# A change to a kernel

A Trainium2 kernel in raw Bass. Each change is traced through the code before it is run; then its result is given, and at the end why.

## The inputs

From the reference program:

~~~python
D_MODEL = 1024
BATCH = 1
SEQ = 256
DEPTH = 2
GRID_W = 64
N_MIXERS = 2
NORM_EPS = 1e-6
ROPE_THETA = 10000.0
RET_HEADS = 4
RET_DK = 256
RET_DV = 512
RET_QK = RET_HEADS * RET_DK
RET_V = RET_HEADS * RET_DV
RET_CHUNK = 128
ATT_HEADS = 8
ATT_KV_HEADS = 2
ATT_HD = 128
ATT_GROUP = ATT_HEADS // ATT_KV_HEADS
ATT_Q = ATT_HEADS * ATT_HD
ATT_KV = ATT_KV_HEADS * ATT_HD
Q_BLOCK = 128
D_FF = 2816
N_EXPERTS = 8
TOP_K = 2
D_FF_EXPERT = 3584
kernel_name = 'hybrid_retention_gqa_moe_adaln_encoder'
_drawn_inputs = setup_inputs
def setup_inputs(seed: int = 0) -> dict:
    key = jax.random.key(seed)
    ks = iter(jax.random.split(key, 40))
    D = D_MODEL
    def nrm(shape, scale):
        return jax.random.normal(next(ks), shape, jnp.float32) * scale
    def gain(n):
        return 1.0 + nrm((n,), 0.02)
    a = 5.0 + jnp.arange(RET_HEADS, dtype=jnp.float32)
    base_logit = jnp.log(2.0 ** a - 1.0)
    inp = {}
    inp['x'] = nrm((BATCH, SEQ, D), 1.0)
    inp['c'] = nrm((BATCH, D), 1.0)
    inp['l0_ada_w'] = nrm((D, 6 * D), 0.5 * D ** -0.5)
    inp['l0_ada_b'] = nrm((6 * D,), 0.01)
    inp['l0_norm1_g'] = gain(D)
    inp['l0_norm2_g'] = gain(D)
    inp['l0_ret_w_in'] = nrm((D, 2 * RET_QK + 2 * RET_V), D ** -0.5)
    inp['l0_ret_decay_logit'] = base_logit[None, :] + nrm((2, RET_HEADS), 0.01)
    inp['l0_ret_gn_g'] = gain(RET_V)
    inp['l0_ret_w_out'] = nrm((RET_V, D), RET_V ** -0.5)
    inp['l0_ffn_w_gate'] = nrm((D, D_FF), D ** -0.5)
    inp['l0_ffn_w_up'] = nrm((D, D_FF), D ** -0.5)
    inp['l0_ffn_w_down'] = nrm((D_FF, D), D_FF ** -0.5)
    inp['l1_ada_w'] = nrm((D, 6 * D), 0.5 * D ** -0.5)
    inp['l1_ada_b'] = nrm((6 * D,), 0.01)
    inp['l1_norm1_g'] = gain(D)
    inp['l1_norm2_g'] = gain(D)
    inp['l1_attn_w_qkv'] = nrm((D, ATT_Q + 2 * ATT_KV), D ** -0.5)
    inp['l1_attn_q_norm_g'] = gain(ATT_HD)
    inp['l1_attn_k_norm_g'] = gain(ATT_HD)
    inp['l1_attn_w_out'] = nrm((ATT_Q, D), ATT_Q ** -0.5)
    inp['l1_moe_w_router'] = nrm((D, N_EXPERTS), D ** -0.5)
    inp['l1_moe_b_router'] = nrm((N_EXPERTS,), 0.01)
    inp['l1_moe_w_gate'] = nrm((N_EXPERTS, D, D_FF_EXPERT), D ** -0.5)
    inp['l1_moe_w_up'] = nrm((N_EXPERTS, D, D_FF_EXPERT), D ** -0.5)
    inp['l1_moe_w_down'] = nrm((N_EXPERTS, D_FF_EXPERT, D), D_FF_EXPERT ** -0.5)
    inp['final_ada_w'] = nrm((D, 2 * D), 0.5 * D ** -0.5)
    inp['final_ada_b'] = nrm((2 * D,), 0.01)
    inp['final_norm_g'] = gain(D)
    return inp
def setup_inputs(seed=0):
    import zlib
    import numpy as np
    out = dict(_drawn_inputs(seed))
    spreads = {}
    factors = {'l0_ada_b': 3.97,
     'l0_norm1_g': 5.802,
     'l0_norm2_g': 5.995,
     'l0_ret_gn_g': 6.686,
     'l1_ada_b': 4.733,
     'l1_norm1_g': 8.0,
     'l1_norm2_g': 18.632,
     'l1_attn_q_norm_g': 8.0,
     'l1_attn_k_norm_g': 8.0,
     'l1_moe_b_router': 29.209,
     'final_ada_b': 4.39,
     'final_norm_g': 7.756}
    for name, (base, spread) in spreads.items():
        noise = np.random.default_rng([zlib.crc32(name.encode()), seed]).standard_normal(out[name].shape)
        drawn = base * np.exp(spread * noise) if base else spread * noise
        out[name] = jnp.asarray(drawn.astype(out[name].dtype))
    for name, factor in factors.items():
        out[name] = (out[name] * factor).astype(out[name].dtype)
    return out
~~~

## The kernel

This version passes the check below. Parts that the changes do not touch are left out, as marked.

~~~python
from contextlib import ExitStack
import numpy as np
import concourse.bass as bass
from concourse import mybir
P = 128
D = 1024
SEQ = 256
TT = SEQ // P
KT = D // P
GRID_W = 64
RH, RDK, RDV = 4, 256, 512
RQK, RV = RH * RDK, RH * RDV
W_IN = 2 * RQK + 2 * RV
AH, AKV, AHD = 8, 2, 128
# ... lines 15 to 35 left out
N_FF = FF // FCH
# ... lines 37 to 44 left out
U_MOE = U_AOUT + 2 * (D // CB)
# ... lines 46 to 49 left out
SLOTS = 128
NOWHERE = 4096
N_TAB = 16
AC = 512
AK = KT // 2
A_IN = 8
A_FIN = A_IN
A_L1 = A_FIN + 4
A_FF = A_L1
A_AT = A_FF + N_FF - 1
A_END = A_AT + 2
# ... lines 61 to 63 left out
C_EPS = C_ONE + P
# ... lines 65 to 98 left out
def encoder(nc, x, l0_ada_w, l0_ada_b, l0_norm2_g, l0_ret_w_in, l0_ret_decay_logit,
# ... lines 100 to 104 left out
    with ctx:
# ... lines 106 to 120 left out
        ada_w = sb("ada_w", [2, AK, AC])
        xT0 = at("xT0", [AK, SEQ], ada_at)
        ada_b = sb("ada_b", [AC])
        ada_acc = sb("ada_acc", [2, AC])
# ... lines 125 to 144 left out
        warm = sb("warm", [8])
# ... lines 146 to 171 left out
        finrow = at("finrow", [AC], R + 62 * KW)
# ... lines 173 to 193 left out
        qtab = at("qtab", [2, TT, AHD], R + 62 * KW)
        ahs = at("ahs", [TT, 4, 10], R + 60 * KW)
        asm = at("asm", [AH, 4, TT], R + 61 * KW)
        hg_hi = at("hg_hi", [KT, SLOTS], R, F32R)
        hg_lo = at("hg_lo", [KT, SLOTS], R + 4 * KW, F32R)
        moe = at("moe", [TT, D], R + 8 * KW)
        hh = at("hh", [TT, D], R + 16 * KW, F32R)
        hl = at("hl", [TT, D], R + 24 * KW, F32R)
# ... lines 202 to 234 left out
        bank = ctx.enter_context(nc.psum_tensor("bank", [P, 8, 512], F32))
# ... lines 236 to 242 left out
        eps = cst[:, C_EPS:C_EPS + 1]
# ... lines 244 to 246 left out
        w_used = sem("w_used")
# ... lines 248 to 319 left out
        arope = sem("arope")
# ... lines 321 to 343 left out
        gath = sem("gath")
        hg_hi_done = sem("hg_hi_done")
        hg_lo_done = sem("hg_lo_done")
# ... lines 347 to 404 left out
        def _(sp):
            sp.sem_inc(w_used, RING)
# ... lines 407 to 418 left out
            def load(b, src, more=0):
                sp.wait_ge(w_used, b + more + 1)
# ... lines 421 to 424 left out
            def load_pair(b, k0, cols, more=0):
                sp.wait_ge(w_used, b + more + 1)
# ... lines 427 to 429 left out
            def load_ada(c, half, w, bias, col, more=0):
                sp.wait_ge(a_free[half], c + 1 + more)
                sp.dma_start(ada_w[:, half], rows(w)[:, AK * half:AK * half + AK, bass.ds(col, AC)]).then_inc(a_load[half], 16)
                if half == 0:
                    sp.dma_start(ada_b[0:1, :], bias.unsqueeze(0)[:, bass.ds(col, AC)]).then_inc(a_load[half], 16)
# ... lines 435 to 459 left out
            for u in range(4, 2 * N_IN):
                load_in(u)
                for a in ((u - 6,) if 6 <= u < 8 else (u - 8,) if 10 <= u else ()):
                    load_ada(a // 2, a % 2, l0_ada_w, l0_ada_b, 2 * D + (a // 2) * AC)
# ... lines 464 to 466 left out
            def load_fin(i):
                load_ada(A_FIN + i // 2, i % 2, final_ada_w, final_ada_b, (i // 2) * AC)
# ... lines 469 to 494 left out
            load_ada(A_FF + 1, 0, l1_ada_w, l1_ada_b, AC)
            with sp.Fori(0, (N_FF - 1) // 2 - 1) as it:
                for q in range(2, 4):
                    load_dense(it, q)
                    load_ada(A_FF + q - 1, 1, l1_ada_w, l1_ada_b, it * (2 * AC) + (q - 1) * AC, it * 2)
                    load_ada(A_FF + q, 0, l1_ada_w, l1_ada_b, it * (2 * AC) + q * AC, it * 2)
            load(U_QKV - 1, fd_v[:, 2 * (N_FF - 1):2 * N_FF, :])
            for k in range(6):
                if k == 3:
                    load_ada(A_AT - 1, 1, l1_ada_w, l1_ada_b, (A_AT - 1 - A_L1) * AC)
# ... lines 505 to 525 left out
            for half in range(2):
                load_ada(A_AT, half, l1_ada_w, l1_ada_b, (A_AT - A_L1) * AC)
            chunks(0, 0, 1, 4)
            load_ada(A_AT + 1, 0, l1_ada_w, l1_ada_b, (A_AT + 1 - A_L1) * AC)
            chunks(0, 0, 4, 5)
            load_ada(A_AT + 1, 1, l1_ada_w, l1_ada_b, (A_AT + 1 - A_L1) * AC)
# ... lines 532 to 544 left out
        def _(pool):
# ... lines 546 to 593 left out
            for n, tab in ((1, ktab), (0, qtab)):
# ... lines 595 to 649 left out
            for t in range(TT):
                for r, dst_ap in enumerate((moe[:, t, :], ysec[t][:, :])):
                    pool.wait_ge(w_used, m + (RING + U_END - 36 + 6 * (2 * t + r)))
# ... lines 653 to 659 left out
        def _(act):
# ... lines 661 to 665 left out
            def high(b, more=0, occ=0):
                act.wait_ge(w_load[b % RING], 32 * (b // RING + 1) + occ * 32)
                if b not in (U_FF + 1, U_QKV + 1):
                    act.wait_ge(w_used, RING + b - HRING + 1 + more)
                nc.scalar.copy(hi_of(b), stage[:, b % RING, :]).then_inc(hi_done, 1)
            def ada_take(c, dst_ap, more=0):
                act.wait_ge(a_sum, 2 + c + 1 + more)
                nc.scalar.copy(dst_ap, bank[:, 3, :]).then_inc(a_out, 1)
            def mod_at(col):
                return mods[:, :, :, :].rearrange("p a b d -> p (a b d)")[:, bass.ds(col, AC)]
            def norm(s, after=(0, 0), tiles=(0, 1)):
                if s != 3 and tiles[0] == 0:
                    nc.scalar.activation(warm[:, s:s + 1], eps, ACT.Sqrt)
# ... lines 679 to 684 left out
                for i, t in enumerate(tiles):
                    act.wait_ge(s_link, n_link[0] - len(tiles) + 1 + i)
                    nc.scalar.activation(root[:, t:t + 1], ssq[:, t:t + 1], ACT.Sqrt, scale=1.0 / D, bias=eps).then_inc(root_done, 1)
# ... lines 688 to 696 left out
            nc.scalar.activation(warm[:, 0:1], eps, ACT.Sqrt)
            for t in range(TT):
# ... lines 699 to 703 left out
                nc.scalar.activation(root[:, t:t + 1], ssq[:, t:t + 1], ACT.Sqrt, scale=1.0 / D, bias=eps).then_inc(root_done, 1)
# ... lines 705 to 719 left out
            def take_chunk(cc):
                act.wait_ge(w_used, RING + U_RET + in_ends(cc) + 1)
# ... lines 722 to 736 left out
            def decay(h):
                act.wait_ge(arg_done, h + 1)
                nc.scalar.activation(dec[:, h], dec[:, h], ACT.Exp, scale=-1.0).then_inc(dec_done, 1)
# ... lines 740 to 747 left out
            for u in range(4, 2 * N_IN + 1):
# ... lines 749 to 752 left out
                if u == 11:
                    ada_take(0, mod_at(2 * D))
                if u >= 14 and u % 2 == 0:
                    c = (u - 12) // 2
                    ada_take(c, mod_at(2 * D + c * AC))
                if u == 6:
                    act.wait_ge(aux_in, 48)
                    link(nc.scalar.activation(decexp[:, :], declog[:, :], ACT.Exp, scale=-1.0))
# ... lines 761 to 768 left out
            nc.scalar.activation(warm[:, 4:5], eps, ACT.Sqrt)
            q_take(1)
            k_take(1)
            def g_roots(h):
                act.wait_ge(mv_done, h + 1)
                i = slice(2 * h, 2 * h + 2)
                nc.scalar.activation(groot[:, i], gmv[:, i, 1], ACT.Sqrt, bias=eps).then_inc(groot_done, 1)
# ... lines 776 to 785 left out
            ada_take(A_IN - 1, mod_at(2 * D + (A_IN - 1) * AC))
# ... lines 787 to 806 left out
            def fin_take(a):
                if a:
                    act.wait_ge(row_out, 16 * a)
                ada_take(A_FIN + a, finrow[:, :])
                act.wait_ge(a_out, 1 + A_FIN + a + 1)
                act.dma_start(fin_dram[0:1, a * AC:(a + 1) * AC], finrow[0:1, :]).then_inc(row_out, 16)
# ... lines 813 to 823 left out
            nc.scalar.activation(warm[:, 1:2], eps, ACT.Sqrt)
            for t in range(TT):
                half_square(t, 0)
                link(nc.scalar.activation(gstat[:, 4 + t, 0:1], gstat[:, t, 0:1], ACT.Identity, scale=1.0 / D, bias=eps))
# ... lines 828 to 831 left out
            def f_silu_step(cc):
                act.wait_ge(w_used, RING + U_FF + 2 if isinstance(cc, int) and cc == 0 else cc * 3 + (RING + U_FF + 1))
# ... lines 834 to 838 left out
            def f_chunk(it, q, pair):
# ... lines 840 to 844 left out
                if pair:
                    ada_take(A_FF + q - 2, mod_at(it * (2 * AC) + (q - 2) * AC), it * 2)
# ... lines 847 to 859 left out
            ada_take(A_AT - 2, mod_at((A_AT - 2 - A_L1) * AC))
# ... lines 861 to 865 left out
            def head_roots(i):
                act.wait_ge(hsum, i + 1)
                hd = slice(AH, AH + AKV) if i == 0 else slice(4 * i - 4, 4 * i)
                nc.scalar.activation(ahs[:, :, 1, hd], ahs[:, :, 0, hd], ACT.Sqrt, scale=1.0 / AHD, bias=eps).then_inc(hroot, 1)
            def aq_take(i):
                act.wait_ge(aq_tr, i + 1)
                dst_ap = akT[:, :, :] if i == 0 else aqT[:, 2 * i - 2:2 * i, :]
                nc.scalar.copy(dst_ap, bank[:, AQ_BANK[i], :].rearrange("p (k n) -> p k n", k=2)).then_inc(aq_out, 1)
            def soft(h):
# ... lines 875 to 877 left out
                for t in range(TT):
                    ins = nc.scalar.activation(prob[:, h % 2, t, :], bank[:, 4 + h % 2, t * SEQ:(t + 1) * SEQ], ACT.Exp,
# ... lines 880 to 888 left out
                act.wait_ge(at_o, h + 1)
                nc.scalar.copy(oT_hi[:, h, :], bank[:, O_BANK[h], 0:SEQ]).then_inc(o_hi, 1)
            def high_o(k):
                b = U_AOUT + k
                act.wait_ge(w_load[b % RING], 32 * (b // RING + 1))
                nc.scalar.copy(hi_o(k), stage[:, b % RING, :]).then_inc(hi_done, 1)
            def qkv_copy(i):
                n = QKV_ORDER[i]
                act.wait_ge(w_used, RING + U_QKV + 2 * i + 2)
                for t in range(TT):
                    nc.scalar.copy(qkv[:, t, n * CB:(n + 1) * CB], bank[:, QKV_BANK[i][t], :]).then_inc(qkv_out, 1)
            def qkv_squares(i):
                if i:
                    act.wait_ge(hsum, i)
                cols = AKV * AHD if i == 0 else 4 * AHD
                for t in range(TT):
                    nc.scalar.activation(asq[:, t, 0:cols], bank[:, QKV_BANK[i][t], 0:cols], ACT.Square).then_inc(sq_done, 1)
            high(U_QKV + 3)
            qkv_copy(0)
            qkv_squares(0)
            high(U_QKV + 4)
            head_roots(0)
            high(U_QKV + 5)
            high_o(0)
            high_o(1)
            qkv_copy(1)
            aq_take(0)
            qkv_squares(1)
            aq_take(1)
# ... lines 918 to 927 stand in the diff
            qkv_copy(2)
            for h in range(AH):
                pT_take(h)
                if h == 0:
# ... lines 932 to 939 stand in the diff
                    act.wait_ge(r_in, 32)
                    nc.scalar.copy(wr_hl[:, :, 0:E], wr[:, :, :]).then_inc(r_w, 1)
                if h == AH - 2:
                    high_o(3)
            nc.scalar.activation(warm[:, 3:4], eps, ACT.Sqrt)
            o_take(AH - 1)
            def copy_rows(t):
                act.wait_ge(h_ready, 2 * 3 + t + 1)
                act.dma_start(h_dram[t * P:(t + 1) * P, :], hs[:, t, :]).then_inc(hrow_out, 16)
                nc.scalar.copy(hh[:, t, :], hs[:, t, :]).then_inc(hh_done, 1)
            def high_e(b, more=0, occ=0):
                act.wait_ge(w_load[b % RING], 32 * (b // RING + 1) + occ * 32)
                nc.scalar.copy(hi_e(b), stage[:, b % RING, :]).then_inc(hi_done, 1)
            high_e(U_MOE)
            norm(3, (10, 12), (0,))
            copy_rows(0)
            high_T(3, (0,))
            norm(3, (10, 12), (1,))
            high_T(3, (1,))
            copy_rows(1)
            act.wait_ge(w_used, RING + U_AOUT + 4)
            high_e(U_MOE + 1)
            high_e(U_MOE + 2)
            act.wait_ge(r_d, 1)
            nc.scalar.activation(rsm[:, :, 5, 0:1], rsm[:, :, 4, 0:1], ACT.Exp).then_inc(r_e, 1)
            high_e(U_MOE + 3)
            act.wait_ge(hl_done, 2)
            act.wait_ge(hrow_out, 32)
            high_e(U_MOE + 4)
            def take_gathered(w):
                act.wait_ge(gath, w * 2 + 1)
                nc.scalar.copy(hg_hi[:, :, :], bank[:, 6:8, :].rearrange("p b (k n) -> p (b k) n", k=4)).then_inc(hg_hi_done, 1)
            def take_rows(w):
                act.wait_ge(g_tr, w + 1)
                act.wait_ge(w_used, w * UNITS_ITEM + (RING + U_MOE - 4))
                nc.scalar.copy(hg_hi[:, :, :], bank[:, 6:8, :].rearrange("p b (k n) -> p (b k) n", k=4)).then_inc(hg_hi_done, 1)
# ... lines 976 to 983 left out
            def e_silu_step(n, used):
                act.wait_ge(w_used, used)
# ... lines 986 to 994 left out
            def take_out(w, used):
                act.wait_ge(w_used, used)
# ... lines 997 to 1020 left out
            for j in range(2, N_EC - 1):
                chunk(U_MOE - 2 + 6 * j, j, 0, 0)
                if j > 3:
                    ada_take(A_AT + j - 4, mod_at((A_AT + j - 4 - A_L1) * AC))
# ... lines 1025 to 1067 left out
        def _(dve):
# ... lines 1069 to 1125 left out
            def residual(s, order, used):
                m = mods[:, s % 2, 2]
                for (n, t, src), u in zip(order, used):
# ... lines 1129 to 1131 left out
                    else:
                        dve.wait_ge(w_used, RING + u)
# ... lines 1134 to 1308 left out
            dve.wait_ge(w_used, RING + U_FF - 1)
# ... lines 1310 to 1319 left out
            dve.wait_ge(w_used, RING + U_FF)
# ... lines 1321 to 1328 left out
            def f_low_act(cc, dst=faT_lo, part=faT_hi):
                dve.wait_ge(f_hi, cc + 1)
                nc.vector.tensor_tensor(dst[:, :, :], bank[:, 2, :].rearrange("p (k n) -> p k n", k=2),
                                        part[:, :, :].bitcast(F32), ALU.subtract).then_inc(f_lo, 1)
# ... lines 1333 to 1357 left out
            scale(2, A_L1 + 4)
            f_units(last, 1)
            ada(A_AT - 2, 1)
# ... lines 1361 to 1369 left out
            for t in range(TT):
                for n in range(2):
                    if t and n:
                        dve.wait_ge(w_used, RING + U_QKV)
# ... lines 1374 to 1407 left out
            def head_rope(first, m, tab, ready):
                dve.wait_ge(qkv_out, ready)
                dve.wait_ge(tab_done, 8)
                x = qkv[:, :, first * AHD:(first + m) * AHD]
                xh = x.rearrange("p t (h d) -> p t h d", h=m)
                part = slice(first // 2 % 2 * 2 * AHD, (first // 2 % 2 * 2 + m) * AHD)
                c, sn = apc[:, :, part], aps[:, :, part]
                for z, j in ((c, 0), (sn, 1)):
                    ins = nc.vector.tensor_tensor(z.rearrange("p t (h d) -> p t h d", h=m), xh,
                                                  tab[:, j, :, :].unsqueeze(2).to_broadcast([P, TT, m, AHD]), ALU.mult)
                link(ins)
                x, c, sn = (z.rearrange("p t (g s i) -> p t g s i", s=2, i=32) for z in (x, c, sn))
                nc.vector.tensor_tensor(x[:, :, :, 0, :], c[:, :, :, 0, :], sn[:, :, :, 1, :], ALU.subtract)
                return nc.vector.tensor_tensor(x[:, :, :, 1, :], c[:, :, :, 1, :], sn[:, :, :, 0, :], ALU.add)
# ... lines 1422 to 1433 left out
            for k in range(2):
                ada_step(A_AT - 1, k)
            low(U_QKV + 3)
            for k in range(2, 5):
                ada_step(A_AT - 1, k)
            link(head_rope(AH, AKV, ktab, TT))
# ... lines 1440 to 1443 left out
            nc.vector.tensor_tensor(kx, kx, ahs[:, :, 2, AH:AH + AKV].unsqueeze(3).to_broadcast([P, TT, AKV, AHD]),
                                    ALU.mult).then_inc(arope, 1)
            low(U_QKV + 5)
            for k in range(5, KT):
                ada_step(A_AT - 1, k)
            head_rope(0, 2, qtab, 2 * TT).then_inc(arope, 1)
            head_rope(2, 2, qtab, 2 * TT).then_inc(arope, 1)
            head_sums(1)
            low_o(0)
            head_scales(1)
            def row_max(h):
                dve.wait_ge(at_sc, h + 1)
                link(nc.vector.tensor_reduce(asm[:, h, 0, :], bank[:, 4 + h % 2, :].rearrange("p (t n) -> p t n", t=TT),
                                             AX.X, ALU.max))
                nc.vector.scalar_tensor_tensor(out=asm[:, h, 1, :], in0=asm[:, h, 0, :], scalar=-1.0,
                                               in1=ahs[:, :, 3, h], op0=ALU.mult, op1=ALU.mult).then_inc(at_max, 1)
            def row_norm(h):
                dve.wait_ge(at_exp, 2 * h + 2)
                link(nc.vector.reciprocal(asm[:, h, 3, :], asm[:, h, 2, :]))
                for t in range(TT):
                    p = prob[:, h % 2, t, :]
                    nc.vector.tensor_scalar(p, p, asm[:, h, 3, t:t + 1], None, ALU.mult).then_inc(at_norm, 1)
            def o_low(h):
                dve.wait_ge(o_hi, h + 1)
                nc.vector.tensor_tensor(oT_lo[:, h, :], bank[:, O_BANK[h], 0:SEQ], oT_hi[:, h, :].bitcast(F32),
                                        ALU.subtract).then_inc(o_lo, 1)
            row_max(0)
            row_max(1)
            low_o(1)
            row_norm(0)
            row_norm(1)
            row_max(2)
            head_sums(2)
            row_max(3)
# ... lines 1478 to 1487 stand in the diff
                row_norm(h + 2)
                o_low(h)
            scale(3, A_AT)
            low_o(2)
            row_norm(7)
            o_low(5)
            dve.wait_ge(r_w, 1)
            nc.vector.tensor_tensor(wr_hl[:, :, E:2 * E], wr[:, :, :], wr_hl[:, :, 0:E].bitcast(F32), ALU.subtract).then_inc(r_w, 1)
            low_o(3)
            o_low(6)
            o_low(7)
            def residual_tile(t):
                m = mods[:, 0, 2]
                for n in range(2):
                    cols = slice(n * CB, (n + 1) * CB)
                    if t == 0:
                        dve.wait_ge(ao_done, n + 1)
                    else:
                        dve.wait_ge(w_used, RING + U_AOUT + 3 + n)
                    link(nc.vector.tensor_tensor(hs[:, t, cols], bank[:, 2 * n + t, :], m[:, cols], ALU.mult))
                    nc.vector.tensor_tensor(xs[:, t, cols], xs[:, t, cols], hs[:, t, cols], ALU.add).then_inc(resid, 1)
            def norm_tile(s, t, after):
                m = mods[:, s % 2]
                dve.wait_ge(scale_done, s + 1)
                dve.wait_ge(resid, after)
                link(nc.vector.tensor_tensor(hs[:, t, :], xs[:, t, :], m[:, 1, :], ALU.mult))
                dve.wait_ge(root_done, 2 * s + t + 1)
                link(nc.vector.reciprocal(rstd[:, t:t + 1], root[:, t:t + 1]))
                nc.vector.scalar_tensor_tensor(out=hs[:, t, :], in0=hs[:, t, :], scalar=rstd[:, t:t + 1],
                                               in1=m[:, 0, :], op0=ALU.mult, op1=ALU.add).then_inc(h_ready, 1)
            def rows_low(t):
                dve.wait_ge(hh_done, t + 1)
                nc.vector.tensor_tensor(hl[:, t, :], hs[:, t, :], hh[:, t, :].bitcast(F32), ALU.subtract).then_inc(hl_done, 1)
# ... lines 1521 to 1534 left out
            link(nc.vector.tensor_tensor(both, bank[:, 0:2, E:2 * E], both, ALU.add))
            for step in range(4):
                for t in range(TT):
                    r = rsm[:, t]
                    if step == 0:
                        ins = nc.vector.max(r[:, 1, :], r[:, 0, :])
                    if step == 1:
                        ins = nc.vector.max_index(ridx[:, t, :], r[:, 1, :], r[:, 0, :])
                    if step == 2:
                        ins = nc.vector.tensor_copy(r[:, 2, :], ridx[:, t, :])
                    if step == 3:
                        nc.vector.tensor_scalar(r[:, 6, :], io8, r[:, 2, 0:1], None, ALU.is_equal)
                        ins = nc.vector.tensor_scalar(r[:, 7, :], io8, r[:, 2, 1:2], None, ALU.is_equal)
                link(ins)
            nc.vector.tensor_tensor(rsm[:, :, 8, :], rsm[:, :, 6, :], rsm[:, :, 7, :], ALU.add).then_inc(r_sel, 1)
            nc.vector.tensor_tensor(rsm[:, :, 4, 0:1], rsm[:, :, 1, 1:2], rsm[:, :, 1, 0:1], ALU.subtract).then_inc(r_d, 1)
            rows_low(1)
            dve.wait_ge(r_rank, 1)
            dve.wait_ge(r_sel, 1)
            ranks = bank[:, 2, 0:16].rearrange("p (t e) -> p t e", t=TT)
            link(nc.vector.scalar_tensor_tensor(out=rsm[:, :, 3, :], in0=ranks, scalar=1000.0,
                                                in1=rsm[:, :, 8, :], op0=ALU.add, op1=ALU.mult))
            link(nc.vector.tensor_scalar(pos[:, :, 0:E], rsm[:, :, 3, :], -1000.0, None, ALU.add))
            nc.vector.tensor_scalar(pos[:, :, E:2 * E], rsm[:, :, 3, :], -1000.0 - SLOTS, None, ALU.add)
            for t in range(TT):
                ins = nc.vector.tensor_scalar(pick[:, t, :], iota, pos[:, t, 0:1], None, ALU.is_equal)
            ins.then_inc(pick_done, 1)
            def choose(tile, col):
                for t in range(TT):
                    ins = nc.vector.tensor_scalar(tile[:, t, :], iota, pos[:, t, col], None, ALU.is_equal)
                return ins
            def low_gathered(w):
                dve.wait_ge(gath, w * 2 + 2)
                nc.vector.tensor_copy(hg_lo[:, :, :], bank[:, 0:2, :].rearrange("p b (k n) -> p (b k) n", k=4)).then_inc(hg_lo_done, 1)
            def e_mul(n, used):
                dve.wait_ge(w_used, used)
                dve.wait_ge(e_silu, n + 1)
                nc.vector.tensor_tensor(eact[:, :], bank[:, 1, :], esil[:, :], ALU.mult).then_inc(e_act, 1)
            def low_rows(w):
                dve.wait_ge(hg_hi_done, w + 1)
                nc.vector.tensor_tensor(hg_lo[:, :, :], bank[:, 6:8, :].rearrange("p b (k n) -> p (b k) n", k=4),
                                        hg_hi[:, :, :].bitcast(F32), ALU.subtract).then_inc(hg_lo_done, 1)
            def e_low_act(n, dst=eaT_lo, part=eaT_hi):
                dve.wait_ge(e_hi, n + 1)
                nc.vector.tensor_tensor(dst[:, :, :], bank[:, 2, :].rearrange("p (k n) -> p k n", k=4),
                                        part[:, :, :].bitcast(F32), ALU.subtract).then_inc(e_lo, 1)
            low_e(U_MOE + 1)
            low_gathered(0)
            low_e(U_MOE + 2)
            low_e(U_MOE + 3)
            q0 = slice(0, 1)
            link(nc.vector.tensor_scalar(rflag[q0, 0, :], bank[q0, 2, 16:24], float(SLOTS), None, ALU.is_gt))
            link(nc.vector.tensor_scalar(rflag[q0, 1, :], cst[q0, C_IOTA:C_IOTA + 8], -1.0, float(N_TAB), ALU.mult, ALU.add))
            link(nc.vector.tensor_tensor(rflag[q0, 2, :], rflag[q0, 0, :], rflag[q0, 1, :], ALU.mult))
            link(nc.vector.max(rflag[q0, 3, :], rflag[q0, 2, :]))
            link(nc.vector.tensor_copy(rtab[q0, 0:E], cst[q0, C_IOTA:C_IOTA + E]))
            link(nc.vector.tensor_copy(rtab[q0, N_TAB:N_TAB + E], cst[q0, C_IOTA:C_IOTA + E]))
            link(nc.vector.tensor_scalar(rtab[q0, E:N_TAB], rflag[q0, 3, :], -1.0, float(N_TAB), ALU.mult, ALU.add))
            link(nc.vector.tensor_scalar(rtab[q0, E:N_TAB], rtab[q0, E:N_TAB], float(E - 1), None, ALU.min))
            link(nc.vector.tensor_scalar(rtab[q0, N_TAB + E:2 * N_TAB], rtab[q0, E:N_TAB], float(E), None, ALU.add))
            link(nc.vector.tensor_reduce(rtab[q0, 2 * N_TAB + 1:2 * N_TAB + 2], rflag[q0, 0, :], AX.X, ALU.add))
            link(nc.vector.tensor_scalar(rtab[q0, 2 * N_TAB:2 * N_TAB + 1], rtab[q0, 2 * N_TAB + 1:2 * N_TAB + 2], float(E), None, ALU.add))
            nc.vector.tensor_copy(meta[q0, 0:2 * N_TAB + 2], rtab[q0, 0:2 * N_TAB + 2]).then_inc(r_meta, 1)
            def weigh_down(n):
                dve.wait_ge(dn_part, n + 1)
                cols = slice(n * CB, (n + 1) * CB)
                nc.vector.scalar_tensor_tensor(out=dnw[n][:, :], in0=bank[:, 4 + n, :], scalar=ix[:, 30:31],
# ... lines 1602 to 1642 left out
            for j in range(2, N_EC - 1):
                b, i = U_MOE - 2 + 6 * j, 4 * (j - 2)
                low_e(b)
                ada_step(A_AT + (i) // KT, (i) % KT)
                e_mul(j - 1, RING + b - 2)
                low_e(b + 1)
                ada_step(A_AT + (i + 1) // KT, (i + 1) % KT)
                low_e(b + 2)
                low_e(b + 3)
                ada_step(A_AT + (i + 2) // KT, (i + 2) % KT)
                e_low_act(j - 1)
                low_e(b + 4)
                ada_step(A_AT + (i + 3) // KT, (i + 3) % KT)
# ... lines 1656 to 1720 left out
        def _(pe):
            mm = nc.tensor.matmul
            def ada_sum(c, more=0):
                pe.wait_ge(a_acc, c + 1 + more)
                pe.wait_ge(a_out, c + 1 + more)
                mm(bank[:, 3, :], ones, ada_acc[:, c % 2, :], start=True, stop=True).then_inc(a_sum, 1)
            def keep_busy(n, b):
                for _ in range(n):
                    mm(bank[:, b, 0:P], ones, ident, start=True, stop=True)
# ... lines 1730 to 1740 left out
            def three(dst_ap, a_hi, a_lo, w_hi, w_lo, first, last):
                mm(dst_ap, a_hi, w_hi, start=first, stop=False)
                mm(dst_ap, a_hi, w_lo, start=False, stop=False)
                return mm(dst_ap, a_lo, w_hi, start=False, stop=last)
# ... lines 1745 to 1749 left out
            def product(b, more, nk, k0, lhs_hi, lhs_lo, dsts, first, last, hT_from=None, tell=False, each=None, between=None):
                h, l = unit(b, nk, more)
                for t, dst_ap in enumerate(dsts):
# ... lines 1753 to 1756 left out
                    for k in range(nk):
# ... lines 1758 to 1760 left out
                        ins = three(dst_ap, lhs_hi[:, k0 + k, tok], lhs_lo[:, k0 + k, tok], h[:, k, :], l[:, k, :],
# ... lines 1762 to 1764 left out
                ins.then_inc(w_used, 1)
            pe.wait_ge(const_in, 16)
            def sum_pre(half):
                pe.wait_ge(p_acc, half + 1)
                for j in range(2 * AK):
                    ins = mm(bank[:, COL_BANK[half], j:j + 1], pre_sum(half)[:, j // AK, (j % AK) * P:(j % AK + 1) * P],
# ... lines 1771 to 1798 left out
            keep_busy(8, 0)
            turn_x()
            keep_busy(24, 0)
            sum_pre(0)
            keep_busy(8, 0)
# ... lines 1804 to 1814 left out
            def scores(h):
# ... lines 1816 to 1819 left out
                for jt in range(TT):
                    for k in range(2):
                        ins = mm(bank[:, 6, jt * SEQ:(jt + 1) * SEQ], rqk[h][:, 1, k, jt * P:(jt + 1) * P],
                                 rqk[h][:, 0, k, :], start=(k == 0), stop=(k == 1))
                ins.then_inc(sc_done, 1)
            def values(h):
# ... lines 1826 to 1829 left out
                for t in range(TT):
                    for jt in range(TT):
                        ins = mm(bank[:, (7, 2)[t], :], dec[:, h, jt * SEQ + t * P:jt * SEQ + (t + 1) * P],
# ... lines 1833 to 1842 left out
            def out_half(i, t):
# ... lines 1844 to 1847 left out
                for k in range(4):
                    ins = three(bank[:, OUT[n][t], :], yT_hi[:, 4 * kg + k, tok], yT_lo[:, 4 * kg + k, tok], h[:, k, :], l[:, k, :],
                                kg == 0 and k == 0, kg == 3 and k == 3)
                if t:
                    ins.then_inc(w_used, 1)
# ... lines 1853 to 1902 left out
            def f_down(b, more, cc, first, last, lhs=(faT_hi, faT_lo), between=None):
                pe.wait_ge(f_lo, cc + 1)
                h, l = unit(b, 2, more)
                for t in range(TT):
                    if t and between is not None:
                        between()
                    for n in range(2):
                        for k in range(2):
                            tok, cols = slice(t * P, (t + 1) * P), slice(n * CB, (n + 1) * CB)
                            ins = three(bank[:, 4 + 2 * t + n, :], lhs[0][:, k, tok], lhs[1][:, k, tok],
# ... lines 1913 to 1915 left out
                ins.then_inc(w_used, 1)
            turn(1, (0,), 0)
            for t in range(TT):
                for j in range(2):
# ... lines 1920 to 1922 left out
                    for k in range(4):
                        if t == 0 and j == 1 and k == 3:
                            turn(1, (1,), 0)
                        ins = three(bank[:, t, :], hT_hi[:, 4 * j + k, tok], hT_lo[:, 4 * j + k, tok], h[:, k, :], l[:, k, :],
                                    j == 0 and k == 0, j == 1 and k == 3)
                    if t:
                        ins.then_inc(w_used, 1)
# ... lines 1930 to 1943 left out
            f_chunk(U_QKV - 7, 0, N_FF - 2, False, A_AT - 3)
            f_gate_up(U_QKV - 4, 0, N_FF - 1)
            f_down(U_QKV - 2, 0, N_FF - 2, False, False, between=lambda: f_turn(N_FF - 1))
            ada_sum(A_AT - 2)
# ... lines 1948 to 1952 left out
            def qkv_half(k, t, between=None):
                i, kg = k // 2, k % 2
                h, l = unit(U_QKV + k, 4)
                tok = slice(t * P, (t + 1) * P)
                for j in range(4):
                    if j == 3 and between is not None:
                        between()
                    ins = three(bank[:, QKV_BANK[i][t], :], hT_hi[:, 4 * kg + j, tok], hT_lo[:, 4 * kg + j, tok],
                                h[:, j, :], l[:, j, :], kg == 0 and j == 0, kg == 1 and j == 3)
                if t == TT - 1:
                    ins.then_inc(w_used, 1)
            def aq_turn(i):
                pe.wait_ge(arope, i + 1)
                for k in range(2):
                    for t in range(TT):
                        hd = AH + k if i == 0 else 2 * i - 2 + k
                        ins = nc.tensor.transpose(bank[:, AQ_BANK[i], k * SEQ + t * P:k * SEQ + (t + 1) * P],
                                                  qkv[:, t, hd * AHD:(hd + 1) * AHD], ident)
                ins.then_inc(aq_tr, 1)
            def a_scores(h):
                if h >= 2:
                    pe.wait_ge(at_exp, 2 * h - 2)
                for t in range(TT):
                    ins = mm(bank[:, 4 + h % 2, t * SEQ:(t + 1) * SEQ], aqT[:, h, t * P:(t + 1) * P],
# ... lines 1977 to 1986 left out
                ins.then_inc(at_tr, 1)
            def a_values(h):
                pe.wait_ge(at_pT, h + 1)
                if h >= 2:
                    pe.wait_ge(o_lo, h - 1)
                vo = (AH + AKV + h // (AH // AKV)) * AHD
                for k in range(TT):
                    ins = mm(bank[:, O_BANK[h], 0:SEQ], qkv[:, k, vo:vo + AHD], probT[:, h % 2, k, :],
                             start=(k == 0), stop=(k == TT - 1))
                ins.then_inc(at_o, 1)
            def ao_unit(k, t):
                kg, n = k // 2, k % 2
                pe.wait_ge(lo_done, U_AOUT + k + 1)
                h = hi_o(k).rearrange("p (k n) -> p k n", k=4)
                l = lo[:, (U_AOUT + k) % RING, :].rearrange("p (k n) -> p k n", k=4)
                tok = slice(t * P, (t + 1) * P)
                for j in range(4):
                    ins = three(bank[:, 2 * n + t, :], oT_hi[:, 4 * kg + j, tok], oT_lo[:, 4 * kg + j, tok],
                                h[:, j, :], l[:, j, :], kg == 0 and j == 0, kg == 1 and j == 3)
                if t == TT - 1:
                    ins.then_inc(w_used, 1)
                elif kg == 1:
                    ins.then_inc(ao_done, 1)
            turn(2, (0,), 2)
            for t in range(TT):
                for k in range(2):
                    pe.wait_ge(hT_done, 4 * 2 + 2 * t + k + 1)
                    qkv_half(k, t, (lambda: turn(2, (1,), 2)) if t == 0 and k == 1 else None)
            qkv_unit(2)
# ... lines 2016 to 2030 stand in the diff
                    pe.wait_ge(aq_out, 3)
                if h in (2, 4):
                    pe.wait_ge(aq_out, 4 + h // 4)
                if h + 2 < AH:
                    a_scores(h + 2)
# ... lines 2036 to 2043 stand in the diff
                    pe.wait_ge(o_lo, 4)
                    ao_unit(0, 0)
                if h == 6:
                    ao_unit(0, 1)
                    pe.wait_ge(aq_out, 5)
                if h == 7:
                    ao_unit(1, 0)
            a_values(AH - 1)
            ao_unit(1, 1)
            pe.wait_ge(o_lo, AH)
            for t in range(TT):
                ao_unit(2, t)
                ao_unit(3, t)
            pe.wait_ge(r_w, 2)
            for t in range(TT):
                turn(3, (t,))
                if t == 0:
                    keep_busy(16, 2)
            for t in range(TT):
                pe.wait_ge(hT_done, 4 * 3 + 2 * t + 2)
                tok = slice(t * P, (t + 1) * P)
                for k in range(KT):
# ... lines 2066 to 2072 stand in the diff
            mm(bank[:, 2, 8:16], ones, rsm[:, 0, 8, :], start=False, stop=True)
            mm(bank[:, 2, 16:24], ones, rsm[:, 0, 8, :], start=True, stop=False)
            mm(bank[:, 2, 16:24], ones, rsm[:, 1, 8, :], start=False, stop=True).then_inc(r_rank, 1)
            def gather(w):
                pe.wait_ge(pick_done, w + 1)
                for part, b0 in ((hh, 6), (hl, 0)):
                    for k in range(KT):
                        for t in range(TT):
                            ins = mm(bank[:, b0 + k // 4, (k % 4) * P:(k % 4 + 1) * P], part[:, t, k * P:(k + 1) * P],
                                     pick[:, t, :], start=(t == 0), stop=(t == TT - 1))
                    ins.then_inc(gath, 1)
            def unit_e(b, nk, more):
                pe.wait_ge(lo_done, b + 1 + more)
                h = hi_e(b).rearrange("p (k n) -> p k n", k=nk)
                l = lo[:, b % RING, :].rearrange("p (k n) -> p k n", k=nk)
                return h, l
            def index_rows(w):
                pe.wait_ge(pick_done, w + 2)
                for t in range(TT):
                    ins = mm(bank[:, 3, 0:9], pick_next[:, t, :].bitcast(F32), tokv[:, t, 0:9], start=(t == 0), stop=(t == TT - 1))
                ins.then_inc(put_tr, 1)
            def turn_pick(ready):
                pe.wait_ge(pick_done, ready)
                for t in range(TT):
                    nc.tensor.transpose(bank[:, 3, t * P:(t + 1) * P], pick[:, t, :].bitcast(F32), ident)
                for t in range(TT):
                    ins = mm(bank[:, 3, SEQ:SEQ + 1], pick[:, t, :].bitcast(F32), tokv[:, t, 9:10], start=(t == 0), stop=(t == TT - 1))
                ins.then_inc(put_tr, 1)
            def turn_rows(w):
                pe.wait_ge(grow_in, w * 16)
                for k in range(KT):
                    ins = nc.tensor.transpose(bank[:, 6 + k // 4, (k % 4) * P:(k % 4 + 1) * P], grow[:, k * P:(k + 1) * P], ident)
                ins.then_inc(g_tr, 1)
            def e_turn(n):
                pe.wait_ge(e_act, n + 1)
                for k in range(4):
                    ins = nc.tensor.transpose(bank[:, 2, k * P:(k + 1) * P], eact[:, k * P:(k + 1) * P], ident)
                ins.then_inc(e_tr, 1)
            def e_down_step(b, more, n, first, last, hi_a=eaT_hi, lo_a=eaT_lo, between=None):
                pe.wait_ge(e_lo, n + 1)
                for g in range(2):
                    h, l = unit_e(b + g, 2, more)
                    for c2 in range(2):
                        for k in range(2):
                            cols = slice(c2 * CB, (c2 + 1) * CB)
                            ins = three(bank[:, 4 + c2, :], hi_a[:, 2 * g + k, :], lo_a[:, 2 * g + k, :], h[:, k, cols],
                                        l[:, k, cols], first and g == 0 and k == 0, last and g == 1 and k == 1)
                    ins.then_inc(w_used, 1)
                    if g == 0 and between is not None:
                        e_turn(between)
            def e_down_last(b, more, n):
                pe.wait_ge(e_lo, n + 1)
                parts = [unit_e(b + g, 2, more) for g in range(2)]
                for c2 in range(2):
                    cols = slice(c2 * CB, (c2 + 1) * CB)
                    for k in range(4):
                        h, l = parts[k // 2]
                        ins = three(bank[:, 4 + c2, :], eaT2_hi[:, k, :], eaT2_lo[:, k, :], h[:, k % 2, cols], l[:, k % 2, cols],
                                    False, k == 3)
                    ins.then_inc(dn_part, 1)
            def scatter():
                pe.wait_ge(put_done, extra + (E + 1))
                for n in range(2):
                    pe.wait_ge(dn_done, n + 1)
                    cols = slice(n * CB, (n + 1) * CB)
                    for t in range(TT):
                        mm(bank[:, (6, 4)[t] + n, :], put[:, t * P:(t + 1) * P], dn_hi[:, cols], start=True, stop=False)
                        mm(bank[:, (6, 4)[t] + n, :], put[:, t * P:(t + 1) * P], dn_lo[:, cols], start=False, stop=True).then_inc(scat, 1)
            def e_half(b, j, more):
                for g in range(2):
                    h, l = unit_e(b + 2 * j + g, 4, more)
                    for k in range(4):
# ... lines 2145 to 2150 stand in the diff
                e_half(b, 1, more)
            def chunk(b, n, more):
                e_gate_up(b, more, n)
                e_down_step(b + 4, more, n - 1, False, False)
                e_turn(n)
            def middle(w):
# ... lines 2157 to 2168 stand in the diff
                mm(bank[:, 3, 16:24], pick[:, t, :].bitcast(F32), tokv[:, t, 0:E], start=(t == 0), stop=(t == TT - 1))
            index_rows(0)
            e_turn(0)
            e_gate_up(U_MOE + 4, 0, 1)
            e_down_step(U_MOE + 8, 0, 0, True, False)
            e_turn(1)
            for j in range(2, N_EC - 1):
                b = U_MOE - 2 + 6 * j
                e_gate_up(b, 0, j)
                if j == 4:
                    pe.wait_ge(put_done, 1)
                    ada_sum(A_AT)
                if j == 5:
                    ada_sum(A_AT + 1)
                e_down_step(b + 4, 0, j - 1, False, False)
                e_turn(j)
            pe.wait_ge(a_out, 1 + A_END)
            pe.wait_ge(r_meta, 1)
            passes = pe.value_load(meta[0:1, 2 * N_TAB:2 * N_TAB + 1], min_val=E, max_val=E + 3)
            with pe.Fori(1, passes) as w:
                m, o = w * UNITS_ITEM, w * N_EC
                turn_rows(w)
                chunk(U_MOE - 8, o - 1, m)
                pe.wait_ge(hg_hi_done, w + 1)
                pe.wait_ge(hg_lo_done, w + 1)
                e_gate_up(U_MOE - 2, m, o)
                e_down_step(U_MOE + 2, m, o - 1, False, True)
                e_turn(o)
                pe.wait_ge(e_act, o + 1)
                e_half(U_MOE + 4, 0, m)
                e_half(U_MOE + 4, 1, m)
# ... lines 2200 to 2234 left out
~~~

## The check

Each version is built for the chip and then run in the instruction-level simulator with its race detector on. The run must end, and the outputs must be finite and agree with the reference within bounds. A version can fail by a data race, a semaphore race, a deadlock, NaN or inf, wrong values, a read of memory that it has not written, or a refusal by the build. The simulator fills memory that was never written with NaN and refuses most reads of bytes that still belong to an earlier tile. The race detector takes semaphore waits and drains, with what follows from them, as order. Queue order serves between TensorE's matmuls and transposes, except in the row-tile case below; on another engine it does not order a compute instruction's write after an earlier compute instruction's read, whatever the distance. It also counts as data races, when nothing orders them, two engines on one PSUM bank and 32-partition quadrant, reads included; two matmuls from different row tiles of one tiling mode into one bank and quadrant; and two Pool instructions in which different Q7 cores both read or both write the same 16 partitions, the cores being counted from each operand's start partition. A wait on an engine's compute instruction covers its earlier compute instructions. Most reads of SBUF or PSUM bytes last written under another tensor's name are refused, padding included.

## Change 1, to the kernel above

~~~diff
--- before.py
+++ after.py
@@ -918,10 +918,11 @@
             act.wait_ge(w_used, RING + U_QKV + 4)
             high_o(2)
             head_roots(1)
+            nc.scalar.activation(warm[:, 6:7], eps, ACT.Exp)
             aq_take(2)
+            ada_take(A_AT - 1, mod_at((A_AT - 1 - A_L1) * AC))
             soft(0)
             soft(1)
-            ada_take(A_AT - 1, mod_at((A_AT - 1 - A_L1) * AC))
             nc.scalar.activation(warm[:, 5:6], eps, ACT.Sqrt)
             act.wait_ge(w_used, RING + U_QKV + 6)
             qkv_squares(2)
@@ -932,8 +933,8 @@
                     head_roots(2)
                 if h + 2 < AH:
                     soft(h + 2)
-                if h in (1, 3):
-                    aq_take(3 + h // 2)
+                if h in (1, 2):
+                    aq_take(2 + h)
                 if h:
                     o_take(h - 1)
                 if h == 4:
@@ -1478,10 +1479,10 @@
             head_rope(4, 2, qtab, 3 * TT).then_inc(arope, 1)
             head_scales(2)
             row_norm(2)
+            head_rope(6, 2, qtab, 3 * TT).then_inc(arope, 1)
             o_low(0)
             row_max(4)
             row_norm(3)
-            head_rope(6, 2, qtab, 3 * TT).then_inc(arope, 1)
             o_low(1)
             for h in range(2, 5):
                 row_max(h + 3)
@@ -2016,15 +2017,15 @@
             qkv_unit(3)
             aq_turn(0)
             qkv_half(4, 0)
+            qkv_half(4, 1)
             aq_turn(1)
-            qkv_half(4, 1)
+            qkv_half(5, 0)
             pe.wait_ge(sq_done, 2 * TT)
             pe.wait_ge(aq_out, 2)
             a_scores(0)
             a_scores(1)
             aq_turn(2)
             ada_sum(A_AT - 1)
-            qkv_half(5, 0)
             qkv_half(5, 1)
             for h in range(AH):
                 if h == 0:
@@ -2036,8 +2037,8 @@
                 a_turn(h)
                 if h == 1:
                     pe.wait_ge(a_out, 1 + A_AT)
-                if h in (1, 3):
-                    aq_turn(3 + h // 2)
+                if h in (1, 2):
+                    aq_turn(2 + h)
                 if h:
                     a_values(h - 1)
                 if h == 5:
@@ -2066,7 +2067,7 @@
                     mm(bank[:, t, 0:2 * E], hT_hi[:, k, tok], wr_hl[:, k, :], start=(k == 0), stop=False)
                     ins = mm(bank[:, t, 0:2 * E], hT_lo[:, k, tok], wr_hl[:, k, :], start=False, stop=(k == KT - 1))
             ins.then_inc(r_mm, 1)
-            keep_busy(9, 5)
+            keep_busy(6, 5)
             pe.wait_ge(r_sel, 1)
             mm(bank[:, 2, 0:8], tri, rsm[:, 0, 8, :], start=True, stop=True)
             mm(bank[:, 2, 8:16], tri, rsm[:, 1, 8, :], start=True, stop=False)
@@ -2145,6 +2146,19 @@
                         ins = three(bank[:, j, :], hg_hi[:, 4 * g + k, :], hg_lo[:, 4 * g + k, :], h[:, k, :], l[:, k, :],
                                     g == 0 and k == 0, g == 1 and k == 3)
                     ins.then_inc(w_used, 1)
+            def first_half():
+                h, l = unit_e(U_MOE, 4, 0)
+                for k in range(4):
+                    mm(bank[:, 0, :], hg_hi[:, k, :], h[:, k, :], start=(k == 0), stop=False)
+                    mm(bank[:, 0, :], hg_hi[:, k, :], l[:, k, :], start=False, stop=False)
+                pe.wait_ge(hg_lo_done, 1)
+                for k in range(4):
+                    ins = mm(bank[:, 0, :], hg_lo[:, k, :], h[:, k, :], start=False, stop=False)
+                ins.then_inc(w_used, 1)
+                h, l = unit_e(U_MOE + 1, 4, 0)
+                for k in range(4):
+                    ins = three(bank[:, 0, :], hg_hi[:, 4 + k, :], hg_lo[:, 4 + k, :], h[:, k, :], l[:, k, :], False, k == 3)
+                ins.then_inc(w_used, 1)
             def e_gate_up(b, more, n):
                 pe.wait_ge(e_act, n)
                 e_half(b, 0, more)
@@ -2157,12 +2171,10 @@
                 with pe.Fori(2, N_EC - 1) as j:
                     chunk(U_MOE + 4, w * N_EC + j, w * UNITS_ITEM + j * 6 - 6)
             pe.wait_ge(hl_done, 2)
-            keep_busy(5, 5)
+            keep_busy(2, 5)
             gather(0)
-            keep_busy(5, 5)
             pe.wait_ge(hg_hi_done, 1)
-            pe.wait_ge(hg_lo_done, 1)
-            e_half(U_MOE, 0, 0)
+            first_half()
             e_half(U_MOE, 1, 0)
             pe.wait_ge(tokv_done, 1)
             for t in range(TT):
~~~

### Trace

1. Hunks in the diff's order.
 - ACT: adds `warm[:, 6:7]` Exp; moves `ada_take(A_AT - 1, ...)` (bank 3, `a_sum`, `a_out`) ahead of `soft(0)`.
 - ACT loop: `aq_take(4)` moves from h=3 to h=2 (`aq_tr`, `aq_out`).
 - DVE: `head_rope(6, 2, ...)` moves ahead of `o_low(0)` (`arope`, `apc`/`aps`, `qkv`).
 - PE: `qkv_half(4, 1)` moves before `aq_turn(1)`, `qkv_half(5, 0)` before the `sq_done` wait (`QKV_BANK[2]`, `w_used`).
 - PE loop: `aq_turn(4)` moves from h=3 to h=2 (`AQ_BANK[4]`).
 - PE: `keep_busy(9, 5)` becomes 6.
 - PE: new `first_half()`, on bank 0, `hg_hi`, `hg_lo`, `w_used`, `lo_done`.
 - PE: fewer `keep_busy` calls around `gather(0)`; `wait_ge(hg_lo_done, 1)` leaves its place before the first product, and `e_half(U_MOE, 0, 0)` becomes `first_half()`.

2. Warm activation. `warm` is `[8]` wide, so column 6 is inside. Its input `eps` is a constant column already used by earlier activations. Column 6 is not written by the other printed warm calls in this region (5, then 3). It closes.

3. `ada_take(A_AT - 1)` before `soft(0)`: does ACT block a thing the PE needs? It waits for `a_sum >= 2 + A_AT`, given by `ada_sum(A_AT - 1)`. That stands on the PE after `a_scores(0)`, `a_scores(1)` and `aq_turn(2)`. Scores 0 and 1 need no `at_exp` because `if h >= 2` guards that wait. `aq_turn(2)` waits `arope >= 3`, from `head_rope(2, 2, ...)`, which comes before `row_max(0)`. The DVE's eight `ada_step(A_AT - 1, k)` also end before that point. No cycle; the bank 3 read still follows `a_sum`.

4. `head_rope(6, 2)`. It needs `qkv_out >= 6`, given by `qkv_copy(2)`, which ACT runs before its head loop. `row_norm(2)` before it needs `at_exp >= 6`, from `soft(2)` at ACT's h=0, fed by `a_scores(2)` at PE h=0. The scratch slice for first=6 is `6 // 2 % 2 = 1`, columns 256 to 511; for first=4 it is slice 0. The last user of slice 1 is `head_rope(2, 2)`, separated by the linked steps of `head_rope(4, 2)`. The order 4 then 6 of `arope` increments stays 4, 5.

5. `aq_turn(4)` at h=2. It waits `arope >= 5`, now met before `o_low(0)`. ACT at h=2 runs `pT_take(2)`, `soft(4)`, then `aq_take(4)` waiting `aq_tr >= 5`. `soft(4)` needs `a_scores(4)`, which the PE issues at h=2 before `aq_turn(4)` after `aq_out >= 4`; `aq_take(3)` at h=1 gives that fourth count. `row_max(4)` follows `o_low(0)`, whose `o_hi >= 1` comes from `o_take(0)` at h=1. No circle is seen. The values of `AQ_BANK[4]` and `O_BANK` are left out, so a bank reuse here cannot be decided.

6. `qkv_half` moves. `qkv_half(4, 1)` follows `aq_turn(0)`, which has waited `arope >= 1`, hence the first key sums. `qkv_half(5, 0)` needs `lo_done` for unit 5, given by `low(U_QKV + 5)`, which the DVE runs before `head_rope(0, 2)`. Its bank, `QKV_BANK[2][0]`, was already opened by `qkv_half(4, 0)`. Last, `w_used` still rises once for unit 4 and once for unit 5. The bank constants are left out; no printed line gives a fault.

7. `keep_busy` trims remove only dummy matmuls into bank 5. Were they carrying an order? They carry no wait or increment, so nothing depended on their count.

8. `first_half()`. Its sums per product are hi·hi and hi·lo for k=0..3, then lo·hi for k=0..3, then `three` on k=4..7 with stop at k=3 of the second group. All 24 matmuls go to bank 0; only k=0's first has `start`. That is the same sum as `e_half(U_MOE, 0, 0)`, and two `w_used` increments stay two. Values are right if the operands and bank are free.

9. Is bank 0 free at the first matmul? `gather(0)` runs `for part, b0 in ((hh, 6), (hl, 0))`, so the `hl` rows for k=0..3 land in bank 0 and k=4..7 in bank 1; then `gath` becomes 2. Their only reader is the DVE's `low_gathered(0)`: `dve.wait_ge(gath, 2)` and `tensor_copy(hg_lo, bank[:, 0:2, :])`, incrementing `hg_lo_done`. Thus bank 0 stays occupied until `hg_lo_done >= 1`.

10. What does the PE wait for before `mm(bank[:, 0, :], hg_hi[:, 0, :], ..., start=True)`? First `hg_hi_done >= 1`, set by ACT's `take_gathered` after `gath >= 1`; it copies banks 6 and 7 and says nothing of the DVE. Then `unit_e(U_MOE, 4, 0)` waits `lo_done >= U_MOE + 1`. Could that count imply the DVE copy? In the DVE stream `low_e(U_MOE + 1)` stands before `low_gathered(0)`, so `lo_done` is at least at that count before the copy begins. It gives no cover.

11. The wait `pe.wait_ge(hg_lo_done, 1)` inside `first_half` follows eight matmuls into bank 0. So the DVE read of banks 0 and 1 and PE writes of bank 0 have no order between them, over all partitions. The Trainium skill's PSUM page says TensorE write against VectorE read on one bank and quadrant is a collision, and bits or addresses do not soften it. Besides, the matmul with `start` would replace `hl` rows before they are copied. Even where the copy wins in time, no semaphore path records it.

12. `e_half(U_MOE, 1, 0)` writes bank 1 only after `first_half`'s wait, so that bank is safe. The single uncovered place is bank 0.

13. Weighing: the attention moves show no cycle in the printed lines, and their open bank constants are no evidence of a fault. The removed `hg_lo_done` cover leaves an unordered PE write against a DVE read of bank 0, on every schedule as far as the detector's order goes. Wrong values would only be a consequence of the same race. The forecast is a data race on PSUM bank 0.

Verdict before the run: it fails with a data race (chance of passing: 3 in 100).

### Result

The version failed with a data race.

~~~text
PsumBankConflict: PSUM bank conflict (core 0): DVE READ(bank) and the earlier PE WRITE(bank) both use PSUM bank 0, partitions 0-31, and nothing orders them: the earlier instruction is PE instruction #2261 and engine DVE is only synchronized with PE instructions through #2259.
Prior Instruction I-6215 :  PE Matmult out=[dt.float32@bank_set:[[4096, 128], [1, 512]]] in=[dt.float32r@lo_50_set+6144:[[12288, 128], [1, 512]], dt.float32r@hg_hi_121_set:[[1024, 128], [1, 128]]] start_tensor_calc=False stop_tensor_calc=False tile_size=(128, 128) tile_position=(0, 0) 
Current Instruction I-3396 : DVE TensorCopy wait:S[gath]>=2 out=[dt.float32r@hg_lo_122_set:[[1024, 128], [1, 1024]]] in=[dt.float32@bank_set:[[4096, 128], [1, 1024]]]  update:S[hg_lo_done]++1
~~~

## Trying a fix

Steps 9 to 11 found it: PE #2261 is `first_half`'s first hi·lo matmul, two past #2259, which `gath` >= 2 covers, and I-3396 is `low_gathered(0)`. The repair can keep the copy off bank 0; banks 4 and 5 preserve the early start.

~~~diff
--- before.py
+++ after.py
@@ -1567,5 +1567,5 @@
             def low_gathered(w):
                 dve.wait_ge(gath, w * 2 + 2)
-                nc.vector.tensor_copy(hg_lo[:, :, :], bank[:, 0:2, :].rearrange("p b (k n) -> p (b k) n", k=4)).then_inc(hg_lo_done, 1)
+                nc.vector.tensor_copy(hg_lo[:, :, :], bank[:, 4:6, :].rearrange("p b (k n) -> p (b k) n", k=4)).then_inc(hg_lo_done, 1)
             def e_mul(n, used):
                 dve.wait_ge(w_used, used)
@@ -2077,5 +2077,5 @@
             def gather(w):
                 pe.wait_ge(pick_done, w + 1)
-                for part, b0 in ((hh, 6), (hl, 0)):
+                for part, b0 in ((hh, 6), (hl, 4)):
                     for k in range(KT):
                         for t in range(TT):
~~~

The copy now reads banks 4 and 5, while the early matmuls write bank 0. Before `gather(0)`, `hl_done` >= 2 covers earlier DVE work and, through `hh_done`, ACT work. The first down products reach bank 4 after `first_half` waits for `hg_lo_done`. No count changes and no dummy matmul follows the gather. Left-out lines could still use these banks, or a later fault may show, but the printed order leaves little risk. Chance of passing: 92 in 100.

The patched version passed the check.

The pass shows that in the patched version, not run on a chip, the copy of the `hl` rows shares no bank and quadrant with a matmul left unordered against it. The eight early matmuls are still unordered against the copy, but they write another bank. This cures the fault: the copy reads banks 4 and 5, and no wait, count or early product is given up. The printed code shows no other place to mend. The attention moves and the `keep_busy` trims were never tested alone, so none of them is proven by itself.

## Why change 1 failed

The deciding rule, from the check's text and the Trainium skill's PSUM page, is that a TensorE write and a VectorE read of one bank and quadrant need an order. Before the change, both copy waits stood ahead of `e_half(U_MOE, 0, 0)`.

A chip could be harmed too: where the two accesses overlap in time, the page gives PSUM_COLLISION and wrong reads, and the `start` product can overwrite rows not yet copied (not run).

The trace in hindsight. The forecast was right, and steps 9 to 11 decided it; they hold.

Steps 5 and 6 left `AQ_BANK`, `O_BANK` and `QKV_BANK` open because their values are left out. The patched version keeps those attention moves, so its pass settles these doubts for the simulator, as it does the deadlock questions of steps 3 to 5. Step 11's second effect, `start` replacing uncopied `hl` rows, is part of the same fault and is absent from the patched version.

To carry over. When a wait for another engine's PSUM copy is moved later past matmuls, check each destination bank of those matmuls against the bank that copy still reads, not only the SBUF operand the wait seems to guard.
